# A change to a kernel

A Trainium2 kernel in Tile. Each change is traced through the code before it is run; then its result is given, and at the end why.

## The inputs

From the reference program:

~~~python
D_MODEL = 1024
BATCH = 1
SEQ = 1024
DEPTH = 1
HEAD_DIM = 64
D_ATTN = D_MODEL // 2
D_RWKV = D_MODEL - D_ATTN
D_MIX = D_ATTN + D_RWKV
N_ATTN_HEADS = D_ATTN // HEAD_DIM
N_RWKV_HEADS = D_RWKV // HEAD_DIM
DILATED_BRANCHES = ((128, 1), (512, 4), (2048, 16))
Q_BLOCK = 128
LORA_DECAY = 32
LORA_AAA = 32
LORA_MV = 32
LORA_GATE = 96
D_FF = 4 * D_MODEL
NORM_EPS = 1e-6
GN_EPS = 64e-5
N_SHIFT = 3 * D_RWKV + LORA_DECAY + LORA_AAA + LORA_GATE
N_COLS_FIRST = 3 * D_ATTN + N_SHIFT
N_COLS_REST = N_COLS_FIRST + LORA_MV
kernel_name = "hybrid_dilated_attn_rwkv7_sandwich"
_drawn_inputs = setup_inputs
def setup_inputs(seed: int = 0) -> dict:
    key = jax.random.key(seed)
    ks = iter(jax.random.split(key, 40))
    f32 = jnp.float32
    nrm = lambda shape, scale: jax.random.normal(next(ks), shape, f32) * scale
    gain = lambda shape: 1.0 + nrm(shape, 0.05)
    L1 = DEPTH - 1
    return {
        "x": nrm((BATCH, SEQ, D_MODEL), 1.0),
        "norm_mix_pre": gain((DEPTH, D_MODEL)),
        "norm_mix_post": gain((DEPTH, D_MODEL)),
        "norm_ffn_pre": gain((DEPTH, D_MODEL)),
        "norm_ffn_post": gain((DEPTH, D_MODEL)),
        "w_in_first": nrm((D_MODEL, N_COLS_FIRST), D_MODEL ** -0.5),
        "w_in_rest": nrm((L1, D_MODEL, N_COLS_REST), D_MODEL ** -0.5),
        "mu_shift": jax.random.uniform(next(ks), (DEPTH, N_SHIFT), f32),
        "mu_shift_mv": jax.random.uniform(next(ks), (L1, LORA_MV), f32),
        "attn_out_gain": gain((DEPTH, D_ATTN)),
        "decay_w0": jax.random.uniform(next(ks), (DEPTH, D_RWKV), f32, -5.0, 0.0),
        "decay_up": nrm((DEPTH, LORA_DECAY, D_RWKV), 0.5 * LORA_DECAY ** -0.5),
        "aaa_a0": nrm((DEPTH, D_RWKV), 0.1),
        "aaa_up": nrm((DEPTH, LORA_AAA, D_RWKV), 0.5 * LORA_AAA ** -0.5),
        "mv_v0": nrm((L1, D_RWKV), 0.5),
        "mv_up": nrm((L1, LORA_MV, D_RWKV), 0.5 * LORA_MV ** -0.5),
        "gate_up": nrm((DEPTH, LORA_GATE, D_RWKV), LORA_GATE ** -0.5),
        "k_k": 0.85 + nrm((DEPTH, D_RWKV), 0.1),
        "k_a": 1.0 + nrm((DEPTH, D_RWKV), 0.1),
        "r_k": nrm((DEPTH, N_RWKV_HEADS, HEAD_DIM), 0.1),
        "gn_w": gain((DEPTH, D_RWKV)),
        "gn_b": nrm((DEPTH, D_RWKV), 0.02),
        "w_out": nrm((DEPTH, D_MIX, D_MODEL), D_MIX ** -0.5),
        "w_ffn_up": nrm((DEPTH, D_MODEL, D_FF), D_MODEL ** -0.5),
        "w_ffn_down": nrm((DEPTH, D_FF, D_MODEL), D_FF ** -0.5),
    }
def setup_inputs(seed=0):
    import zlib
    import numpy as np
    out = dict(_drawn_inputs(seed))
    spreads = {}
    factors = {'decay_up': 5.252, 'aaa_a0': 3.836, 'gn_w': 3.302, 'gn_b': 8.0}
    for name, (base, spread) in spreads.items():
        noise = np.random.default_rng([zlib.crc32(name.encode()), seed]).standard_normal(out[name].shape)
        drawn = base * np.exp(spread * noise) if base else spread * noise
        out[name] = __import__('jax').numpy.asarray(drawn.astype(out[name].dtype))
    for name, factor in factors.items():
        out[name] = (out[name] * factor).astype(out[name].dtype)
    return out
~~~

## The kernel

This version passes the check below. Parts that the changes do not touch are left out, as marked.

~~~python
# ... lines 1 to 4 stand in the diff
from concourse import mybir
F32 = mybir.dt.float32
F32R = mybir.dt.float32r
I32 = mybir.dt.int32
AF = mybir.ActivationFunctionType
OP = mybir.AluOpType
AX = mybir.AxisListType
PSUM = bass.MemoryType.PSUM
DRAM = bass.MemoryType.DRAM
P = 128
S = 1024
D = 1024
KB = D // P
NH = 8
DH = 64
CH = 64
DFF = 4 * D
NORM_EPS = 1e-6
GN_EPS = 64e-5
MAGIC = 0x5F3759DF
DECAY = 0.5 * math.exp(-0.5)
NEG = 1e30
XG = (0, 1, 0, 1, 1, 0, 1, 0)
# ... lines 28 to 34 stand in the diff
    dbg = dbg or {}
    def mm(o, lhsT, rhs, start=True, stop=True):
        return PE.matmul(o, lhsT, rhs, start=start, stop=stop, skip_group_check=True)
    def mm3(o, lh, ll, rh, rl, start, stop):
        mm(o, lh, rh, start, False)
        mm(o, ll, rh, False, False)
        mm(o, lh, rl, False, stop)
    with (
        tc.tile_pool(name="const", bufs=1) as cp,
        tc.tile_pool(name="stage", bufs=2) as stg,
        tc.tile_pool(name="small", bufs=2) as sm,
        tc.tile_pool(name="psum", bufs=2, space=PSUM) as ps,
        tc.tile_pool(name="dram", bufs=1, space=DRAM) as dp,
    ):
        c = cp.tile([P, CC_N], F32, name="cst")
# ... lines 50 to 56 stand in the diff
            m = sm.tile([P, 64], F32, name=f"rsm_{nm}", tag="rsm" + tg)[:p, :n]
            V.tensor_scalar(ti, xin.bitcast(I32), 1, None, op0=OP.logical_shift_right)
            V.tensor_scalar(y.bitcast(I32), ti, -1, MAGIC, op0=OP.mult, op1=OP.add)
            for _ in range(3):
                V.tensor_tensor(m, y, y, OP.mult)
                V.scalar_tensor_tensor(m, m, -0.5, xin, OP.mult, OP.mult)
                V.scalar_tensor_tensor(y, m, 1.5, y, OP.add, OP.mult)
# ... lines 64 to 67 left out
        def rstd1(y, ssum, nm):
            sq_, v_, m = (sm.tile([P, 1], F32, name=f"r1{c_}_{nm}", tag="r1" + c_, bufs=4) for c_ in "svm")
            A.activation(sq_, ssum, AF.Sqrt, scale=1.0 / D, bias=eps)
            V.tensor_scalar(v_, ssum, -0.5 / D, -0.5 * NORM_EPS, op0=OP.mult, op1=OP.add)
            V.reciprocal(y, sq_)
            V.tensor_tensor(m, y, y, OP.mult)
            V.tensor_tensor(m, m, v_, OP.mult)
            V.scalar_tensor_tensor(y, m, 1.5, y, OP.add, OP.mult)
        r_d = dp.tile([S, 512], F32, name="r_d")
        a_d = dp.tile([S, 512], F32, name="a_d")
        g_d = dp.tile([S, 512], F32, name="g_d")
# ... lines 79 to 84 stand in the diff
        hpool = left.__enter__()
        hT = hpool.tile([P, 2, KB, S], F32R, name="hT", tag="big")
        ev_ctx = tc.tile_pool(name="ev", bufs=2)
        evp = ev_ctx.__enter__()
        def gcopy(dst, src):
            G.tensor_scalar(dst, src, 1.0, 0.0, op0=OP.mult, op1=OP.add)
        def load_w(src, nm):
            raw = stg.tile([P, KB, P], F32, name=f"wr_{nm}", tag="wr")
            nc.sync.dma_start(raw, src)
            hi = stg.tile([P, KB, P], F32R, name=f"wh_{nm}", tag="wh")
            lo = stg.tile([P, KB, P], F32R, name=f"wl_{nm}", tag="wl")
            A.activation(hi, raw, AF.Copy)
            return raw, hi, lo
        wslab = lambda i: win[i].rearrange("p (k m) -> p k m", k=KB)
        def proj_mm(nm, hf, hi, lo):
            pz = ps.tile([P, 512], F32, name=f"z_{nm}_{hf}", tag="z")
            ts = slice(hf * 512, hf * 512 + 512)
            for k in range(KB):
                mm3(pz, hi[:, k, :], lo[:, k, :], hT[:, 0, k, ts], hT[:, 1, k, ts], k == 0, k == KB - 1)
            return pz
        def proj(nm, blk, evac):
            raw, hi, lo = load_w(wslab(blk), nm)
# ... lines 107 to 114 left out
        with tc.tile_pool(name="xin", bufs=1, side="right") as xp:
# ... lines 116 to 118 left out
            one = l0.tile([1, P], F32, name="one")
# ... lines 120 to 124 left out
            def norm_x(t):
                xt, tt = xs[t], slice(t * P, (t + 1) * P)
                sq = xp.tile([P, D], mybir.dt.bfloat16, name=f"xsq{t}", tag="sq")
# ... lines 128 to 136 left out
                for q in range(2):
                    tag = ("w", "w") if t % 2 == 0 else ("a", "b")
                    pt = ps.tile([P, 4, P], F32, name=f"xT{t}_{q}", tag=tag[q], bufs=2 if tag[q] == "w" else 1)
# ... lines 140 to 238 left out
        ka2 = cp.tile([P, 8], F32, name="ka2")
        V.tensor_scalar(ka2[:, 0:4], pr[:, PC_KA:PC_KA + 4], 0.5, None, op0=OP.mult)
        V.tensor_scalar(ka2[:, 4:8], pr[:, PC_KA:PC_KA + 4], -0.5, 1.0, op0=OP.mult, op1=OP.add)
        mk32 = cp.tile([P, 64], I32, name="mk32")
        V.tensor_copy(mk32, c[:, CC_MK32:CC_MK32 + 64])
        with tc.tile_pool(name="lora", bufs=1, side="right") as lp:
# ... lines 245 to 260 left out
            V.scalar_tensor_tensor(sg[0:32], z2[:, 0:S], pr[0:32, PC_MUL + 1:PC_MUL + 2], sg[0:32], OP.mult, OP.add)
            A.activation(sg[0:32], sg[0:32], AF.Tanh, scale=0.5)
            A.activation(sg[64:128], zl[64:128], AF.Tanh, scale=0.5)
            V.tensor_scalar(sg[0:32], sg[0:32], 0.5, 0.5, op0=OP.mult, op1=OP.add)
            V.tensor_scalar(sg[64:128], sg[64:128], 0.5, 0.5, op0=OP.mult, op1=OP.add)
            sgh = lp.tile([P, S], F32R, name="sgh")
            sgl = lp.tile([P, S], F32R, name="sgl")
            A.activation(sgh, sg, AF.Copy)
            V.tensor_tensor(sgl, sg, sgh.bitcast(F32), OP.subtract)
            for t in range(8):
                pg = ps.tile([P, 512], F32, name=f"g{t}", tag="w")
                tt = slice(t * P, (t + 1) * P)
                mm3(pg, sgh[:, tt], sgl[:, tt], gh, gl, True, True)
                go = lp.tile([P, 512], F32, name=f"go{t}", tag="go", bufs=2)
                A.activation(go, pg, AF.Copy)
                nc.scalar.dma_start(g_d[t * P:(t + 1) * P, :], go)
        l0_ctx.__exit__(None, None, None)
        rk_ctx = tc.tile_pool(name="rwkv", bufs=1, side="right")
        rp = rk_ctx.__enter__()
        def d_full(d, h):
            v = d[h * 8:h * 8 + 8]
            return bass.AP(tensor=v.tensor, offset=v.offset, ap=[[64, 64], [4160, 8], [1, 64]])
# ... lines 283 to 400 stand in the diff
                V.tensor_tensor(t, Gt[:, i, i + 1:].unsqueeze(1).to_broadcast([64, nj, nk]),
# ... lines 402 to 516 stand in the diff
                zt_ = evp.tile([P, 512], F32, name=f"ev_{nm}_{hf}", tag="ev", bufs=3)
                if shift:
                    zb = evp.tile([P, 513], F32, name=f"eb_{nm}_{hf}", tag="eb")
                    if hf == 0:
                        G.memset(zb[:, 0:1], 0.0)
                    else:
                        gcopy(zb[:, 0:1], last[0][:, 512:513])
                    last[0] = zb
                    A.activation(zb[:, 1:513], pz, AF.Copy, scale=pr[:, PC_MU + i:PC_MU + i + 1])
                    A.activation(zt_, pz, AF.Copy, scale=mu1[:, i:i + 1])
# ... lines 527 to 552 stand in the diff
        evp = ev_ctx.__enter__()
        w2_ctx = tc.tile_pool(name="w2", bufs=4, side="right")
        w2p = w2_ctx.__enter__()
        at_ctx = tc.tile_pool(name="attn", bufs=2, side="right")
        ap_ = at_ctx.__enter__()
        stripT = ap_.tile([P, S], F32, name="stripT", bufs=1)
        nc.sync.dma_start(stripT, strip)
        def attn_pair(p):
            QS, KH, KL = [], [], []
            for h in range(2):
                qr = ap_.tile([P, S], F32, name=f"qr{p}_{h}", tag="raw")
                for d in range(2):
                    nc.sync.dma_start(qr[own[d]], zs_d[12 + p, h * 64:h * 64 + 64, :])
                qs = ap_.tile([P, S], F32R, name=f"qs{p}_{h}", tag="qs")
                G.tensor_scalar(qs, qr, -0.125, 0.0, op0=OP.mult, op1=OP.add)
                V.scalar_tensor_tensor(qs[64:128], qr[64:128], -0.125, qs[64:128].bitcast(F32), OP.mult, OP.subtract)
                QS.append(qs)
            for h in range(2):
                kr = ap_.tile([P, S], F32, name=f"kr{p}_{h}", tag="raw")
                for d in range(2):
                    nc.sync.dma_start(kr[own[d]], zs_d[16 + p, h * 64:h * 64 + 64, :])
# ... lines 574 to 582 left out
            for q in range(2):
                pt = ps.tile([P, 4, P], F32, name=f"vt{p}_{q}", tag="y", bufs=1)
# ... lines 585 to 590 left out
            def av(po, i, ii, PTs):
# ... lines 592 to 594 left out
            for qg in range(2):
                po = ps.tile([P, 4, P], F32, name=f"po{p}_{qg}", tag="b", bufs=1)
                for ii in range(4):
# ... lines 598 to 600 left out
                    for h in range(2):
# ... lines 602 to 604 left out
                        for k in range(nbk):
                            lo, hi = 512 * k, min(w, 512 * k + 512)
# ... lines 607 to 616 left out
                        for k in range(nbk):
                            nb_ = min(4, i + 1 - 4 * k)
                            pt = ps.tile([P, 4, P], F32, name=f"pT{p}_{i}_{h}_{k}", tag="ac"[k], bufs=1)
# ... lines 620 to 632 left out
                pt = ps.tile([P, 4, P], F32, name=f"pot{p}_{qg}", tag="y", bufs=1)
                for ii in range(4):
                    PE.transpose(pt[:, ii], oT[:, ii], ident)
                V.reciprocal(rden[:, 4 * qg:4 * qg + 4], den[:, 4 * qg:4 * qg + 4])
                ao = ap_.tile([P, 4, 2, 64], F32, name=f"ao{p}_{qg}", tag="oT", bufs=1)
                V.tensor_tensor(ao.rearrange("p t h c -> p (t h) c"), pt.rearrange("p t (h c) -> p (t h) c", h=2),
                                rden[:, 4 * qg:4 * qg + 4].rearrange("p t h -> p (t h)").unsqueeze(2).to_broadcast([P, 8, 64]), OP.mult)
# ... lines 640 to 642 left out
        def load_wo(k, pool, tag):
# ... lines 644 to 646 left out
            if k < 4:
                ga = pr[:, PC_GATT + k:PC_GATT + k + 1]
                A.activation(w[:, 0], raw, AF.Copy, scale=ga)
                V.scalar_tensor_tensor(w[:, 1], raw, ga, w[:, 0].bitcast(F32), OP.mult, OP.subtract)
            else:
                A.activation(w[:, 0], raw, AF.Copy)
                G.tensor_tensor(w[:, 1], raw, w[:, 0].bitcast(F32), OP.subtract)
        for p in range(3):
# ... lines 655 to 661 stand in the diff
                load_wo(3 + 2 * p, w2p, "w2")
        ev_ctx.__exit__(None, None, None)
        left.__exit__(None, None, None)
        if "R" in dbg:
            nc.sync.dma_start(dbg["R"], r_d)
        mix_ctx = tc.tile_pool(name="mix", bufs=2)
# ... lines 668 to 671 left out
        nc.sync.dma_start(gpM, grow[1:2, :].to_broadcast([P, D]))
        gF = mp.tile([P, D], F32, name="gF", bufs=1)
        nc.sync.dma_start(gF, grow[2:3, :].to_broadcast([P, D]))
        BF = mybir.dt.bfloat16
        sa = cp.tile([P, 2, 8], F32, name="sa")
        def half_t(t, m, g, tag):
            pt = ps.tile([P, 4, P], F32, name=f"mxt{g}{t}", tag=tag, bufs=2 if tag in "zw" else 1)
            for j in range(4):
                PE.transpose(pt[:, j], m[:, j * P:(j + 1) * P], ident)
            mx = stg.tile([P, 2, 4, P], F32R, name=f"mx{g}{t}", tag="wh" if g == "r" else "wl")
            A.activation(mx[:, 0], pt, AF.Copy)
# ... lines 683 to 688 left out
        def half_a(t, tag):
# ... lines 690 to 692 left out
            s_ = sa[:, 0, t:t + 1]
# ... lines 694 to 704 left out
        def mix_x1(t, pm, y=None):
            tt = slice(t * P, (t + 1) * P)
            xt = mp.tile([P, D], F32, name=f"xr{t}", tag="xr", bufs=1)
            nc.sync.dma_start(xt, x[tt, :])
            st = sm.tile([P, 8], F32, name=f"st{t}", tag="st", bufs=4)
            jm = mp.tile([P, 512], BF, name=f"jm{t}", tag="jm", bufs=1)
            if y is None:
                y = mp.tile([P, D], F32, name=f"y{t}", tag="y")
                src = pm
            else:
                src = [y[:, n * 512:n * 512 + 512] for n in range(2)]
# ... lines 716 to 734 left out
        def mix_h2(t, yg):
            tt = slice(t * P, (t + 1) * P)
            for q in range(2):
                pt = ps.tile([P, 4, P], F32, name=f"h2t{t}_{q}", tag="cy"[q], bufs=1)
# ... lines 739 to 744 left out
        with tc.high_priority(offset=PRI[3]):
# ... lines 746 to 800 left out
        with tc.tile_pool(name="ffn", bufs=1) as fp:
# ... lines 802 to 804 left out
            for fb in range(NFB):
                FB = BL[fb]
                us, ws = [], []
                for j in range(FB):
                    cb = sum(BL[:fb]) + j
                    hi, lo = early[cb] if cb in early else up_w(cb)
                    u = fp.tile([P, 2, S], F32R, name=f"u{cb}", tag="u", bufs=4)
                    for hf in range(2):
                        ts = slice(hf * 512, hf * 512 + 512)
# ... lines 814 to 827 left out
                for t in range(8):
                    tt = slice(t * P, (t + 1) * P)
                    for n in range(2):
# ... lines 831 to 838 left out
                        if fb == NFB - 1:
                            if n == 0:
                                xt = stg.tile([P, D], F32, name=f"xf{t}", tag="wr")
                                nc.sync.dma_start(xt, x_d[tt, :])
                                st = sm.tile([P, 8], F32, name=f"sf{t}", tag="st", bufs=4)
# ... lines 844 to 855 left out
def host_layout(inp):
    f = lambda n: np.asarray(inp[n])
    t = {}
    t["x"] = f("x")[0]
    par = np.zeros((P, PC_N), np.float32)
    cb = lambda v: v.reshape(-1, P).T
# ... lines 862 to 869 left out
    par[:, PC_A0:PC_A0 + 4] = cb(f("aaa_a0")[0])
    par[:, PC_KK:PC_KK + 4] = cb(f("k_k")[0])
    par[:, PC_KA:PC_KA + 4] = cb(f("k_a")[0])
    par[:, PC_RK:PC_RK + 4] = cb(f("r_k")[0].reshape(-1))
    t["par"] = par
    cst = np.zeros((P, CC_N), np.float32)
# ... lines 876 to 883 stand in the diff
    cst[:, CC_MK32:CC_MK32 + 64] = np.tile(m32, (2, 1))
    d = np.arange(P)[:, None] + 896 - np.arange(1024)[None, :]
    cnt = ((d >= 0) & (d <= 128)) * 1.0 + ((d >= 0) & (d <= 512) & (d % 4 == 0)) + ((d >= 0) & (d % 16 == 0))
    t["strip"] = np.where(cnt > 0, -np.log(np.maximum(cnt, 1)), NEG).astype(np.float32)
    t["cst"] = cst
    w = f("w_in_first")
    tile_w = lambda m: m.reshape(KB, P, -1, P).transpose(2, 1, 0, 3).reshape(-1, P, KB * P)
    blocks = [tile_w(w[:, 3072:3200]), tile_w(np.tile(w[:, 3200:3232], (1, 4))), tile_w(w[:, 1536:3072]), tile_w(w[:, :1536])]
    t["win"] = np.ascontiguousarray(np.concatenate(blocks, 0))
    t["wup_lora"] = np.ascontiguousarray(np.stack([f("decay_up")[0], f("aaa_up")[0]], 1))
    t["gup"] = f("gate_up")[0]
    t["gnwb"] = np.concatenate([f("gn_w"), f("gn_b")], 0)
    t["grow"] = np.concatenate([f("norm_mix_pre"), f("norm_mix_post"), f("norm_ffn_pre"), f("norm_ffn_post")], 0)
    t["wout"] = f("w_out")[0]
    t["wup"] = np.ascontiguousarray(tile_w(f("w_ffn_up")[0]))
    t["wdown"] = f("w_ffn_down")[0]
    return t
_INS = ["x", "par", "cst", "strip", "win", "wup_lora", "gup", "gnwb", "grow", "wout", "wup", "wdown"]
def kernel(**inputs):
    import concourse.bacc as _bacc
    from concourse.bass_utils import run_bass_kernel_spmd as _run
# ... lines 905 to 907 left out
    for name in _INS:
        a = np.ascontiguousarray(t[name])
        arrays[f"in_{name}_dram"] = a
        args.append(nc.dram_tensor(f"in_{name}_dram", a.shape, mybir.dt.from_np(a.dtype), kind="ExternalInput").ap())
    args.append(nc.dram_tensor("out_0_dram", (S, D), F32, kind="ExternalOutput").ap())
# ... lines 913 to 916 left out
~~~

## The check

Each version is built for the chip and then run in the instruction-level simulator with its race detector on. The run must end, and the outputs must be finite and agree with the reference within bounds. A version can fail by a data race, a semaphore race, a deadlock, NaN or inf, wrong values, a read of memory that it has not written, or a refusal by the build. The simulator fills memory that was never written with NaN and refuses most reads of bytes that still belong to an earlier tile. Tile gives a tile its slot at its first write; tiles of one tag take their slots in the order in which the code first writes them, while other ready work may be reordered; a deadlock over slots is found when the kernel is built.

## Change 1, to the kernel above

~~~diff
--- before.py
+++ after.py
@@ -1,4 +1,5 @@
 import math
+from contextlib import nullcontext
 import numpy as np
 import concourse.bass as bass
 import concourse.tile as tile
@@ -28,7 +29,7 @@
 PRI = (300, 600, 3500, 2500)
 PC_GPRE, PC_GFFN, PC_GATT, PC_MU, PC_MUL = 0, 8, 16, 20, 32
 PC_W0, PC_A0, PC_KK, PC_KA, PC_RK, PC_N = 34, 38, 42, 46, 50, 54
-CC_ID, CC_BONE, CC_MASK, CC_MK32, CC_N = 0, 128, 130, 322, 386
+CC_ID, CC_BONE, CC_MASK, CC_MK32, CC_N = 0, 128, 130, 258, 322
 def hybrid_kernel(tc, x, par, cst, strip, win, wup_lora, gup, gnwb, grow, wout, wup, wdown, out, dbg=None):
     nc = tc.nc
     PE, V, A, G = nc.tensor, nc.vector, nc.scalar, nc.gpsimd
@@ -50,7 +51,7 @@
         pr = cp.tile([P, PC_N], F32, name="par")
         ident = c[:, CC_ID:CC_ID + 128]
         bone = c[:, CC_BONE:CC_BONE + 2]
-        mask = c[:, CC_MASK:CC_MASK + 192].rearrange("p (a t) -> p a t", a=3)
+        mask = c[:, CC_MASK:CC_MASK + 128].rearrange("p (a t) -> p a t", a=2)
         def rsqrt(y, xin, n, nm, tg=""):
             p = xin.shape[0]
             ti = sm.tile([P, 64], I32, name=f"rsi_{nm}", tag="rsi" + tg)[:p, :n]
@@ -79,6 +80,10 @@
         x_d = dp.tile([S, D], F32, name="x_d")
         t_d = dp.tile([2, 512, S], F32, name="t_d")
         zs_d = dp.tile([24, P, S], F32, name="zs_d")
+        ar_d = dp.tile([8, P, 2, 4, P], F32, name="ar_d")
+        bk_d = dp.tile([8, P, 2, 4, P], F32, name="bk_d")
+        v_d = dp.tile([S, 512], F32, name="v_d")
+        vc_d = dp.tile([S, 512], F32, name="vc_d")
         n_d = [dp.tile([16, 4160], F32, name=f"n_d{i}") for i in range(3)]
         z_d = [dp.tile([16, 4160], F32, name=f"z_d{i}") for i in range(3)]
         left = tc.tile_pool(name="hT", bufs=1)
@@ -283,118 +288,127 @@
         def d_blk(d):
             v = d[0:16]
             return bass.AP(tensor=v.tensor, offset=v.offset, ap=[[1040, 64], [64, 16], [1, 16]])
-        NC8 = 8
-        NBUF = 2
         own = (slice(0, 64), slice(64, 128))
-        def names(B, qt):
-            nm = f"{B}_{qt}"
-            def t5(name, tag=None, bufs=1):
-                return rp.tile([P, 512], F32, name=f"{name}_{nm}", tag=tag or name, bufs=bufs)
-            def t8(name, tag=None, bufs=1):
-                return rp.tile([P, NC8, 64], F32, name=f"{name}_{nm}", tag=tag or name, bufs=bufs)
-            def bank(name, tag, shape=(P, NC8, 64), bufs=1):
-                return ps.tile(list(shape), F32, name=f"{name}_{nm}", tag=tag, bufs=bufs)
-            return nm, slice(qt * 256, qt * 256 + 256), slice(2 * B * P, 2 * (B + 1) * P), t5, t8, bank
-        c3 = lambda ap: ap.rearrange("p (c t) -> p c t", c=NC8)
+        lo, hi = own
         fl = lambda ap: ap.rearrange("p a t -> p (a t)")
-        two = lambda ap: ap.rearrange("p (a t) -> p a t", a=2)
-        rows = lambda d: d.rearrange("(a p) t -> p a t", p=P)
-        slabs = lambda i, ts: zs_d[i:i + 2, :, ts].rearrange("a p t -> p a t")
-        halves = [slice(0, 256), slice(256, 512)]
-        def stage_a(B, qt):
-            nm, ts, bs, t5, t8, bank = names(B, qt)
-            col = lambda base, a: pr[:, base + 2 * B + a:base + 2 * B + a + 1]
-            cum, k_, tha, r_ = t5("cum"), t5("kz"), t5("tha"), t5("rz")
-            nc.sync.dma_start(two(cum), rows(t_d[0, bs, ts]))
-            nc.sync.dma_start(two(k_), slabs(4 + 2 * B, ts))
-            nc.sync.dma_start(two(tha), rows(t_d[1, bs, ts]))
-            nc.sync.dma_start(two(r_), slabs(2 * B, ts))
-            Pt = rp.tile([P, NC8, 65], F32, name=f"P_{nm}", tag="P")
-            G.memset(Pt[:, :, 0:1], 1.0)
-            A.activation(Pt[:, :, 1:65], c3(cum), AF.Exp, scale=-DECAY)
-            A.activation(cum, cum, AF.Exp, scale=DECAY)
-            Pi = cum
-            Pc = sm.tile([P, NC8], F32, name=f"Pc_{nm}", tag="Pc", bufs=4)
-            G.tensor_scalar(Pc, Pt[:, :, 64], 1.0, 0.0, op0=OP.mult, op1=OP.add)
-            sq = t5("sq")
-            for a, hv in enumerate(halves):
-                A.activation(sq[:, hv], k_[:, hv], AF.Square, scale=col(PC_KK, a))
-            pst = bank("pst", "a", (P, 512))
-            for t in range(4):
-                mm(pst[:, 2 * t:2 * t + 2], sq[:, t * P:(t + 1) * P], bone)
-            n1 = sm.tile([P, 8], F32, name=f"n1_{nm}", tag="n1")
-            n2 = sm.tile([P, 8], F32, name=f"n2_{nm}", tag="n2")
-            V.tensor_scalar(n1, pst[:, 0:8], 1e-24, None, op0=OP.max)
-            rsqrt(n2, n1, 8, f"kk{nm}", "k")
-            nb = t5("nb", "sq")
-            V.tensor_copy(nb.rearrange("p (a c) -> p a c", c=64), n2.unsqueeze(2).to_broadcast([P, 8, 64]))
-            pn = bank("pn", "a", (P, 512))
-            for t in range(4):
-                PE.transpose(pn[:, t * P:(t + 1) * P], nb[:, t * P:(t + 1) * P], ident)
-            kk = t5("kk")
-            for a, hv in enumerate(halves):
-                V.scalar_tensor_tensor(kk[:, hv], k_[:, hv], col(PC_KK, a), pn[:, hv], OP.mult, OP.mult)
-            AM = rp.tile([P, NC8, 3, 64], F32, name=f"AM_{nm}", tag="AM", bufs=3)
-            K3 = rp.tile([P, NC8, 3, 64], F32, name=f"K3_{nm}", tag="K3")
-            G.tensor_tensor(AM[:, :, 1, :], c3(r_), Pt[:, :, 1:65], OP.mult)
-            V.tensor_tensor(AM[0:64, :, 0, :], c3(kk)[0:64], Pt[0:64, :, 0:64], OP.mult)
-            G.tensor_tensor(AM[64:128, :, 2, :], c3(kk)[64:128], Pt[64:128, :, 0:64], OP.mult)
-            b2 = t5("b2", "sq")
-            V.scalar_tensor_tensor(b2, tha, 1.0, kk, OP.add, OP.mult)
-            V.tensor_tensor(K3[0:64, :, 0, :], c3(b2)[0:64], c3(Pi)[0:64], OP.mult)
-            V.tensor_tensor(K3[64:128, :, 2, :], c3(b2)[64:128], c3(Pi)[64:128], OP.mult)
-            km = tha
-            for a, hv in enumerate(halves):
-                b = 2 * B + a
-                V.tensor_scalar(km[:, hv], tha[:, hv], ka2[:, b:b + 1], ka2[:, 4 + b:5 + b], op0=OP.mult, op1=OP.add)
-            V.tensor_tensor(km, km, k_, OP.mult)
-            V.tensor_tensor(K3[:, :, 1, :], c3(km), c3(Pi), OP.mult)
-            RBK = rp.tile([P, 2, NC8, 64], F32, name=f"RBK_{nm}", tag="RBK", bufs=3)
-            N = t8("N", bufs=2)
-            mb = lambda i, sl: mask[sl, i:i + 1, :].to_broadcast([sl.stop - sl.start, 4, 64])
-            lo, hi, al = own[0], own[1], slice(0, 128)
-            for g in range(2):
-                cs = slice(4 * g, 4 * g + 4)
-                p0, p1 = (ps.tile([P, 4, P], F32, name=f"p{h}_{nm}_{g}", tag="w") for h in range(2))
-                for i in range(4):
-                    cc = 4 * g + i
-                    mm(p0[:, i], fl(K3[lo, cc, 0:2]), fl(AM[lo, cc, 0:2]))
-                    mm(p1[:, i], fl(K3[hi, cc, 1:3]), fl(AM[hi, cc, 1:3]))
-                V.tensor_tensor(N[lo, cs], p0[lo, :, 0:64], mb(2, lo), OP.mult)
-                V.tensor_tensor(N[hi, cs], p1[hi, :, 64:128], mb(2, hi), OP.mult)
-                V.tensor_tensor(AM[hi, cs, 0, :], p0[hi, :, 0:64], mb(1, hi), OP.mult)
-                V.tensor_tensor(AM[lo, cs, 2, :], p1[lo, :, 64:128], mb(1, lo), OP.mult)
-                V.tensor_tensor(RBK[:, 0, cs], p0[:, :, 64:128], mb(0, al), OP.mult)
-                V.tensor_tensor(RBK[:, 1, cs], p1[:, :, 0:64], mb(0, al), OP.mult)
-            nd = n_d[(4 * B + qt) % 3]
+        c8 = lambda ap: ap.rearrange("p (c t) -> p c t", t=64)
+        bc = lambda ap, n: ap.unsqueeze(2).to_broadcast([ap.shape[0], ap.shape[1], n])
+        PcL = rp.tile([64, 16, 4, 2], F32, name="PcL")
+        BON = rp.tile([P, 8, 4, 2], F32, name="BON")
+        gwb = rp.tile([P, 2, 512], F32, name="gwb")
+        for q in range(2):
+            nc.sync.dma_start(gwb[:, q], gnwb[q:q + 1, :].to_broadcast([P, 512]))
+        TRs = [rp.tile([P, 2, 4, 2, 2, 64], F32, name=f"TR{i}") for i in range(2)]
+        Zps = [rp.tile([P, 17, 64], F32, name=f"Zp{i}") for i in range(2)]
+        Rts = [rp.tile([P, 8, 64], F32, name=f"Rt{i}") for i in range(2)]
+        for i in range(2):
+            G.memset(TRs[i][hi].rearrange("p c q h s t -> p (c q h) s t")[:, :, 1, :], 0.0)
+            G.memset(Zps[i], 0.0)
+            G.memset(Rts[i], 0.0)
+        def t5(name, tag, bufs=1):
+            return rp.tile([P, 512], F32, name=name, tag=tag, bufs=bufs)
+        def bank(name, tag, shape=(P, 8, 64), bufs=1):
+            return ps.tile(list(shape), F32, name=name, tag=tag, bufs=bufs)
+        def pre_pair(p):
+            col = lambda base: pr[:, base + p:base + p + 1]
+            bs, hv = slice(p * P, (p + 1) * P), (slice(0, 512), slice(512, 1024))
+            ks = []
+            pst = bank(f"pst{p}", "a", (P, 512))
+            for f in range(2):
+                k_ = t5(f"kz{p}_{f}", "Y", 2)
+                nc.sync.dma_start(k_, zs_d[4 + p, :, hv[f]])
+                ks.append(k_)
+                sq = t5(f"sq{p}_{f}", "bv")
+                A.activation(sq, k_, AF.Square, scale=col(PC_KK))
+                for t in range(4):
+                    mm(pst[:, 8 * f + 2 * t:8 * f + 2 * t + 2], sq[:, t * P:(t + 1) * P], bone)
+            n1 = sm.tile([P, 16], F32, name=f"n1_{p}", tag="n1")
+            n2 = sm.tile([P, 16], F32, name=f"n2_{p}", tag="n2")
+            V.tensor_scalar(n1, pst[:, 0:16], 1e-24, None, op0=OP.max)
+            rsqrt(n2, n1, 16, f"kk{p}", "k")
+            for f in range(2):
+                k_ = ks[f]
+                cum, tha, r_ = t5(f"cum{p}_{f}", "W"), t5(f"tha{p}_{f}", "Z"), t5(f"rz{p}_{f}", "N", 2)
+                nc.sync.dma_start(cum, t_d[0, bs, hv[f]])
+                nc.sync.dma_start(tha, t_d[1, bs, hv[f]])
+                nc.sync.dma_start(r_, zs_d[p, :, hv[f]])
+                Pt = rp.tile([P, 8, 65], F32, name=f"P{p}_{f}", tag="P")
+                G.memset(Pt[:, :, 0:1], 1.0)
+                A.activation(Pt[:, :, 1:65], c8(cum), AF.Exp, scale=-DECAY)
+                A.activation(cum, cum, AF.Exp, scale=DECAY)
+                for h in range(2):
+                    gcopy(PcL[:, 8 * f:8 * f + 8, p, h], Pt[own[h], :, 64])
+                nb = t5(f"nb{p}_{f}", "bv")
+                V.tensor_copy(c8(nb), bc(n2[:, 8 * f:8 * f + 8], 64))
+                pn = bank(f"pn{p}_{f}", "b", (P, 512))
+                for t in range(4):
+                    PE.transpose(pn[:, t * P:(t + 1) * P], nb[:, t * P:(t + 1) * P], ident)
+                kk = t5(f"kk{p}_{f}", "gg")
+                V.scalar_tensor_tensor(kk, k_, col(PC_KK), pn, OP.mult, OP.mult)
+                km = t5(f"km{p}_{f}", "X")
+                A.activation(km, tha, AF.Identity, scale=ka2[:, p:p + 1], bias=ka2[:, 4 + p:5 + p])
+                V.tensor_tensor(km, km, k_, OP.mult)
+                ar = rp.tile([P, 8, 2, 64], F32, name=f"ar{p}_{f}", tag="HV", bufs=2)
+                bk = rp.tile([P, 8, 2, 64], F32, name=f"bk{p}_{f}", tag=("AR", "K3")[f])
+                G.tensor_tensor(ar[:, :, 1, :], c8(r_), Pt[:, :, 1:65], OP.mult)
+                V.tensor_tensor(ar[:, :, 0, :], c8(kk), Pt[:, :, 0:64], OP.mult)
+                V.scalar_tensor_tensor(tha, tha, 1.0, kk, OP.add, OP.mult)
+                V.tensor_tensor(bk[:, :, 0, :], c8(tha), c8(cum), OP.mult)
+                V.tensor_tensor(bk[:, :, 1, :], c8(km), c8(cum), OP.mult)
+                for d, src in ((ar_d, ar), (bk_d, bk)):
+                    for c_ in range(2):
+                        nc.sync.dma_start(d[4 * f:4 * f + 4, :, c_, p, :].rearrange("t n m -> n t m"),
+                                          src[:, c_::2].rearrange("p t s m -> p t (s m)"))
+                V.scalar_tensor_tensor(r_, r_, col(PC_RK), km, OP.mult, OP.mult)
+                pb = bank(f"pb{p}_{f}", "a", (P, 512))
+                for t in range(4):
+                    mm(pb[:, 2 * t:2 * t + 2], r_[:, t * P:(t + 1) * P], bone)
+                V.tensor_copy(BON[:, 4 * f:4 * f + 4, p, :], pb[:, 0:8].rearrange("p (t h) -> p t h", h=2))
+        def stage_a(n, after):
+            ar = rp.tile([P, 2, 4, 2, 64], F32, name=f"AR{n}", tag="AR")
+            k3 = rp.tile([P, 2, 4, 2, 64], F32, name=f"K3{n}", tag="K3")
+            fm = lambda t: t.rearrange("p c q s m -> p (c q s m)")
+            nc.sync.dma_start(fm(ar), ar_d[n].rearrange("n c q m -> n (c q m)"))
+            nc.sync.dma_start(fm(k3), bk_d[n].rearrange("n c q m -> n (c q m)"))
+            T1 = rp.tile([P, 2, 4, 2, 2, 64], F32, name=f"T1_{n}", tag="T1", bufs=2)
+            T2 = TRs[n % 2]
+            N = rp.tile([P, 8, 64], F32, name=f"N{n}", tag="N", bufs=2)
+            for c_ in range(2):
+                pp = [bank(f"p{h}_{n}_{c_}", "w", (P, 4, 2, 64), 2) for h in range(2)]
+                with tc.issue_after(after) if after is not None else nullcontext():
+                  for q in range(4):
+                    for h in range(2):
+                        mm(pp[h][:, q], k3[own[h], c_, q].rearrange("p s m -> p (s m)"), ar[own[h], c_, q].rearrange("p s m -> p (s m)"))
+                for h in range(2):
+                    V.tensor_tensor(T1[:, c_, :, h], pp[h], mask.unsqueeze(1).to_broadcast([P, 4, 2, 64]), OP.mult)
+            nd = n_d[n % 3]
             for h in range(2):
-                nc.sync.dma_start(d_full(nd, h), N[own[h]])
-            for a, hv in enumerate(halves):
-                V.scalar_tensor_tensor(r_[:, hv], r_[:, hv], col(PC_RK, a), km[:, hv], OP.mult, OP.mult)
-            bon = sm.tile([P, 8], F32, name=f"bon_{nm}", tag="bon", bufs=4)
-            pb = bank("pb", "a", (P, 512))
-            for t in range(4):
-                mm(pb[:, 2 * t:2 * t + 2], r_[:, t * P:(t + 1) * P], bone)
-            V.tensor_copy(bon, pb[:, 0:8])
-            TK = rp.tile([P, 2, NC8, 64], F32, name=f"TK_{nm}", tag="TK", bufs=3)
+                src = T1[lo, :, :, h, 0, :].rearrange("p c q m -> p (c q) m")
+                nc.sync.dma_start(d_full(nd, h), src)
+                nc.sync.dma_start(N[own[h]], src)
+            flat = lambda t: t.rearrange("p c q h s m -> p (c q h) s m")
+            A.activation(flat(T2[lo])[:, :, 1, :], flat(T1[lo])[:, :, 1, :], AF.Copy)
             for h in range(2):
-                pt = bank(f"ptk{h}", "a")
-                for cc in range(NC8):
-                    PE.transpose(pt[:, cc], fl(K3[own[h], cc, h:h + 2]), ident[own[h], own[h]])
-                A.activation(TK[:, h], pt, AF.Copy)
-            return dict(AM=AM, RBK=RBK, N=N, TK=TK, bon=bon, Pc=Pc)
-        def stage_b(B, qt, st):
-            nm, ts, bs, t5, t8, bank = names(B, qt)
+                nc.sync.dma_start(T1[lo, :, :, h].rearrange("p c q s m -> p (c q) (s m)"),
+                                  ar_d[n, own[h]].rearrange("n c q m -> n (c q) m"))
+            for c_ in range(2):
+                pt = bank(f"ptk{n}_{c_}", "a", (P, 4, 2, 64))
+                for q in range(4):
+                    for h in range(2):
+                        PE.transpose(pt[:, q, h], k3[own[h], c_, q].rearrange("p s m -> p (s m)"), ident[own[h], own[h]])
+                A.activation(T2[:, c_, :, :, 0, :].rearrange("p q h m -> p (q h) m"), pt.rearrange("p q h m -> p (q h) m"), AF.Copy)
+            return dict(T1=T1, T2=T2, N=N)
+        def stage_b(n, st):
             N = st["N"]
-            nd, zd = n_d[(4 * B + qt) % 3], z_d[(4 * B + qt) % 3]
-            Gt = rp.tile([64, 16, 16], F32, name=f"G_{nm}", tag="G", bufs=2)
+            nd, zd = n_d[n % 3], z_d[n % 3]
+            Gt = rp.tile([64, 16, 16], F32, name=f"G{n}", tag="G", bufs=2)
             nc.sync.dma_start(Gt, d_blk(nd))
-            Zt = rp.tile([64, 16, 16], F32, name=f"Zt_{nm}", tag="Zt")
+            Zt = rp.tile([64, 16, 16], F32, name=f"Zt{n}", tag="Zt")
             G.memset(Zt, 0.0)
             Zf, Gf = fl(Zt), fl(Gt)
             G.memset(Zf[:, 0:256:17], 1.0)
             V.tensor_copy(Zf[:, 1:255:17], Gf[:, 1:255:17])
-            tmp = rp.tile([64, 256], F32, name=f"tmp_{nm}", tag="tmp")
+            tmp = rp.tile([64, 256], F32, name=f"tmp{n}", tag="tmp")
             for i in range(13, -1, -1):
                 nj, nk = 14 - i, 15 - i
                 t = tmp[:, :nj * nk].rearrange("p (j k) -> p j k", j=nj)
@@ -402,115 +416,105 @@
                                 Zt[:, i + 1:, i + 2:].rearrange("p k j -> p j k"), OP.mult)
                 V.tensor_reduce(Zt[:, i, i + 2:], t, axis=AX.X, op=OP.add)
             nc.sync.dma_start(d_blk(zd), Zt)
-            Z = t8("Z", bufs=2)
+            Z = rp.tile([P, 8, 64], F32, name=f"Z{n}", tag="Z")
             for h in range(2):
                 nc.sync.dma_start(Z[own[h]], d_full(zd, h))
-            X, W = t8("X"), t8("W")
+            X = rp.tile([P, 8, 64], F32, name=f"X{n}", tag="X")
+            W = rp.tile([P, 8, 64], F32, name=f"W{n}", tag="W")
             V.transpose(fl(X), fl(Z))
-            pu = bank("qu1", "b")
-            for cc in range(NC8):
+            pu = bank(f"qu1_{n}", "b")
+            for cc in range(8):
                 for h in (0, 64):
                     mm(pu[h:h + 64, cc], N[h:h + 64, cc], X[h:h + 64, cc])
             A.activation(W, pu, AF.Copy)
-            pu = bank("qu2", "b")
-            for cc in range(NC8):
+            pu = bank(f"qu2_{n}", "b")
+            for cc in range(8):
                 for h in (0, 64):
                     mm(pu[h:h + 64, cc], W[h:h + 64, cc], Z[h:h + 64, cc])
-            V.copy_predicated(Z, mk32.unsqueeze(1).to_broadcast([P, NC8, 64]), pu)
+            V.copy_predicated(Z, mk32.unsqueeze(1).to_broadcast([P, 8, 64]), pu)
             V.transpose(fl(X), fl(Z))
-            pu = bank("qu3", "b", (P, NC8, 32))
-            for cc in range(NC8):
+            pu = bank(f"qu3_{n}", "b", (P, 8, 32))
+            for cc in range(8):
                 for h in (0, 64):
                     mm(pu[h + 32:h + 64, cc], N[h:h + 32, cc, 32:64], X[h:h + 32, cc, 0:32])
             for h in (0, 64):
                 A.activation(W[h + 32:h + 64, :, 0:32], pu[h + 32:h + 64], AF.Copy)
-            pu = bank("qu4", "b", (P, NC8, 32))
-            for cc in range(NC8):
+            pu = bank(f"qu4_{n}", "b", (P, 8, 32))
+            for cc in range(8):
                 for h in (0, 64):
                     mm(pu[h:h + 32, cc], W[h + 32:h + 64, cc, 0:32], Z[h + 32:h + 64, cc, 32:64])
-            for h in (0, 64):
-                A.activation(Z[h:h + 32, :, 32:64], pu[h:h + 32], AF.Copy)
-            st["Z"] = Z
-        def stage_c(B, qt, st, prev):
-            nm, ts, bs, t5, t8, bank = names(B, qt)
-            AM, RBK, TK, Z, bon, Pc = (st[k] for k in ("AM", "RBK", "TK", "Z", "bon", "Pc"))
-            v_ = t5("vz")
-            nc.sync.dma_start(two(v_), slabs(8 + 2 * B, ts))
-            HV = rp.tile([P, 2, NC8, 64], F32, name=f"HV_{nm}", tag="HV")
-            VU = rp.tile([P, 2, NC8, 64], F32, name=f"VU_{nm}", tag="VU")
-            pv = bank("pv", "y", (P, 4, 2, 64))
+            Zp = Zps[n % 2]
+            zv = Zp[:, 0:16].rearrange("p (c h) m -> p c h m", h=2)
+            for h in range(2):
+                A.activation(zv[lo, :, h, :], Z[own[h]], AF.Copy, scale=-0.5)
+            for h in range(2):
+                A.activation(zv[0:32, :, h, 32:64], pu[64 * h:64 * h + 32], AF.Copy, scale=-0.5)
+            st["Zp"] = Zp
+        def stage_c(n, st, HV, nHV):
+            T1, T2, Zp = st["T1"], st["T2"], st["Zp"]
+            VU = rp.tile([P, 2, 8, 64], F32, name=f"VU{n}", tag="VU")
+            Y = t5(f"Y{n}", "Y", 2)
+            for c_ in range(2):
+                tt = slice(n * P + 64 * c_, n * P + 64 * c_ + 64)
+                nc.sync.dma_start(fl(VU[hi, c_]), vc_d[tt, :])
+            for c_ in range(2):
+                O = bank(f"O{n}_{c_}", "c")
+                for i in range(8):
+                    mm(O[:, i], T1[:, c_, i // 2, i % 2].rearrange("p s m -> p (s m)"), HV[:, c_, i], i == 0, False)
+                Rt = Rts[c_]
+                A.activation(Rt[lo], O[lo], AF.Copy)
+                HX = rp.tile([64, 8, 64], F32, name=f"HX{n}_{c_}", tag="HX")
+                G.tensor_tensor(HX, HV[lo, c_], Rt[lo], OP.subtract)
+                U = bank(f"U{n}_{c_}", "y")
+                for i in range(8):
+                    mm(U[:, i], fl(Zp[:, 8 * c_ + i:8 * c_ + i + 2]), Rt[:, i])
+                A.activation(VU[lo, c_], U[lo], AF.Copy)
+                for i in range(8):
+                    ends[n] = mm(O[:, i], T2[:, c_, i // 2, i % 2].rearrange("p s m -> p (s m)"), VU[:, c_, i], False, True).ins
+                A.activation(c8(Y)[own[c_]], O[hi], AF.Copy)
+                if n == 7 and c_ == 1:
+                    break
+                dst = HV[lo, 1] if c_ == 0 else nHV[lo, 0]
+                V.tensor_tensor(HX, O[lo], HX, OP.add)
+                V.tensor_tensor(dst, HX, bc(PcL[:, 2 * n + c_].rearrange("p q h -> p (q h)"), 64), OP.mult)
+            ts = slice(n * P, (n + 1) * P)
+            ysq = t5(f"ysq{n}", "ysq")
+            A.activation(ysq, Y, AF.Square)
+            vr = sm.tile([P, 8], F32, name=f"vr{n}", tag="vr")
+            rs = sm.tile([P, 8], F32, name=f"rs{n}", tag="rs")
+            V.tensor_reduce(vr, c8(ysq), axis=AX.X, op=OP.add)
+            V.tensor_scalar(vr, vr, 1.0 / DH, GN_EPS, op0=OP.mult, op1=OP.add)
+            rsqrt(rs, vr, 8, f"gn{n}", "g")
+            bv, gg = t5(f"bv{n}", "bv"), t5(f"gg{n}", "gg")
+            nc.sync.dma_start(bv, v_d[ts, :])
+            nc.sync.dma_start(gg, g_d[ts, :])
+            V.tensor_tensor(c8(bv), c8(bv), bc(BON[:, n].rearrange("p q h -> p (q h)"), 64), OP.mult)
+            G.tensor_tensor(bv, bv, gwb[:, 1], OP.add)
+            V.tensor_tensor(c8(Y), c8(Y), bc(rs, 64), OP.mult)
+            G.tensor_tensor(Y, Y, gwb[:, 0], OP.mult)
+            V.tensor_tensor(Y, Y, bv, OP.add)
+            G.tensor_tensor(Y, Y, gg, OP.mult)
+            nc.sync.dma_start(r_d[ts, :], Y)
+        def new_HV(n):
+            HV = rp.tile([P, 2, 8, 64], F32, name=f"HV{n}", tag="HV", bufs=2)
+            for c_ in range(2):
+                tt = slice(n * P + 64 * c_, n * P + 64 * c_ + 64)
+                nc.sync.dma_start(fl(HV[hi, c_]), vc_d[tt, :])
+            return HV
+        def v_out(p, hf, zt_):
+            pv = bank(f"pv{p}_{hf}", "y")
             for t in range(4):
-                PE.transpose(fl(pv[:, t]), v_[:, t * P:(t + 1) * P], ident)
-            mv = sm.tile([P, 4, 2], F32, name=f"mv_{nm}", tag="mv")
-            V.tensor_reduce(fl(mv), pv.rearrange("p t h c -> p (t h) c"), axis=AX.X, op=OP.add)
-            V.tensor_scalar(fl(mv), fl(mv), 1.0 / DH, None, op0=OP.mult)
-            bv = rp.tile([P, 2, 2 * P], F32, name=f"bv_{nm}", tag="bv")
-            for a in range(2):
-                V.tensor_tensor(bv[:, :, a * P:(a + 1) * P].rearrange("p t (h c) -> p t h c", h=2), pv[:, 2 * a:2 * a + 2],
-                                bon[:, 4 * a:4 * a + 4].rearrange("p (t h) -> p t h", h=2).unsqueeze(3).to_broadcast([P, 2, 2, 64]), OP.mult)
-            for q in range(2):
-                for h in range(2):
-                    V.tensor_tensor(HV[own[1 - h], h, q::2, :], pv[own[q], :, h, :],
-                                    mv[own[q], :, h:h + 1].to_broadcast([64, 4, 64]), OP.subtract)
-            A.activation(VU[64:128, 0], HV[64:128, 0], AF.Copy)
-            A.activation(VU[0:64, 1], HV[0:64, 1], AF.Copy)
-            for h in range(2):
-                if prev is None:
-                    G.memset(HV[own[h], h, 0:8:4, :], 0.0)
-                else:
-                    A.activation(HV[own[h], h, 0:8:4, :], prev[own[h]], AF.Copy)
-            nxt = rp.tile([P, 2, 64], F32, name=f"Hn_{nm}", tag="Hn", bufs=2) if qt < 3 else None
-            for ci in range(4):
-                pc = ps.tile([P, 3, 2, 64], F32, name=f"pc_{nm}_{ci}", tag="c", bufs=1)
-                cs = [(a, h, 4 * a + ci) for a in range(2) for h in range(2)]
-                for a, h, cc in cs:
-                    mm(pc[own[h], 0, a], AM[:, cc, 2 * h, :], HV[:, h, cc, :])
-                Rt = sm.tile([P, 2, 64], F32, name=f"R_{nm}_{ci}", tag="R")
-                A.activation(Rt, pc[:, 0], AF.Copy)
-                for a, h, cc in cs:
-                    lastmm = mm(pc[own[h], 1, a], Z[own[h], cc], Rt[own[h], a])
-                V.tensor_scalar(VU[own[0], 0, ci:8:4, :], pc[own[0], 1], -0.5, None, op0=OP.mult)
-                A.activation(VU[own[1], 1, ci:8:4, :], pc[own[1], 1], AF.Copy, scale=-0.5)
-                if ci == 3 and qt == 3:
-                    break
-                for a, h, cc in cs:
-                    mm(pc[own[h], 2, a], TK[:, h, cc, :], VU[:, h, cc, :])
-                HP = sm.tile([P, 2, 64], F32, name=f"HP_{nm}_{ci}", tag="HP")
-                for a, h, cc in cs:
-                    hs = own[h]
-                    A.activation(HP[hs, a], HV[hs, h, cc, :], AF.Copy, scale=Pc[hs, cc:cc + 1])
-                    dst = nxt[hs, a] if ci == 3 else HV[hs, h, cc + 1, :]
-                    V.scalar_tensor_tensor(dst, pc[hs, 2, a], Pc[hs, cc:cc + 1], HP[hs, a], OP.mult, OP.add)
-            py = [ps.tile([P, 4, 64], F32, name=f"py{h}_{nm}", tag="w") for h in range(2)]
-            with tc.issue_after(lastmm.ins):
-                for cc in range(NC8):
-                    o = own[cc % 2]
-                    for h in range(2):
-                        mm(py[h][o, cc // 2], RBK[:, h, cc, :], VU[:, h, cc, :], True, False)
-                        mm(py[h][o, cc // 2], AM[own[h], cc, 1, :], HV[own[h], h, cc, :], False, True)
-            ysq = rp.tile([P, 2, 4, 64], F32, name=f"ysq_{nm}", tag="ysq")
-            for h in range(2):
-                A.activation(ysq[:, h], py[h], AF.Square)
-            vr = sm.tile([P, 8], F32, name=f"vr_{nm}", tag="vr")
-            rs = sm.tile([P, 8], F32, name=f"rs_{nm}", tag="rs")
-            V.tensor_reduce(vr, ysq.rearrange("p h t c -> p (h t) c"), axis=AX.X, op=OP.add)
-            V.tensor_scalar(vr, vr, 1.0 / DH, GN_EPS, op0=OP.mult, op1=OP.add)
-            rsqrt(rs, vr, 8, f"gn{nm}", "g")
-            yo = rp.tile([P, 2, 2 * P], F32, name=f"yo_{nm}", tag="yo")
-            for h in range(2):
-                V.tensor_tensor(yo.rearrange("p t (a c) -> p a t c", a=2)[:, :, :, own[h]], py[h].rearrange("p (a t) c -> p a t c", a=2),
-                                rs[:, 4 * h:4 * h + 4].rearrange("p (a t) -> p a t", a=2).unsqueeze(3).to_broadcast([P, 2, 2, 64]), OP.mult)
-            gg = rp.tile([P, 2, 2 * P], F32, name=f"gg_{nm}", tag="gg")
-            nc.sync.dma_start(gg, g_d[ts, bs].rearrange("(t p) c -> p t c", p=P))
-            gn = rp.tile([P, 2, 2 * P], F32, name=f"gn_{nm}", tag="gn")
-            for q in range(2):
-                nc.sync.dma_start(gn[:, q], gnwb[q:q + 1, bs].to_broadcast([P, 2 * P]))
-            G.tensor_tensor(yo, yo, gn[:, 0].unsqueeze(1).to_broadcast([P, 2, 2 * P]), OP.mult)
-            G.tensor_tensor(bv, bv, gn[:, 1].unsqueeze(1).to_broadcast([P, 2, 2 * P]), OP.add)
-            V.tensor_tensor(yo, yo, bv, OP.add)
-            G.tensor_tensor(yo, yo, gg, OP.mult)
-            nc.sync.dma_start(r_d[ts, bs].rearrange("(t p) c -> p t c", p=P), yo)
-            return nxt
+                PE.transpose(fl(pv[:, 2 * t:2 * t + 2]), zt_[:, t * P:(t + 1) * P], ident)
+            mv = sm.tile([P, 8], F32, name=f"mv{p}_{hf}", tag="mv")
+            V.tensor_reduce(mv, pv, axis=AX.X, op=OP.add)
+            V.tensor_scalar(mv, mv, 1.0 / DH, None, op0=OP.mult)
+            vt = evp.tile([P, 512], F32, name=f"vt{p}_{hf}", tag="ev", bufs=3)
+            vc = evp.tile([P, 512], F32, name=f"vc{p}_{hf}", tag="ev", bufs=3)
+            A.activation(c8(vt), pv, AF.Copy)
+            V.tensor_tensor(c8(vc), pv, bc(mv, 64), OP.subtract)
+            for d, src in ((v_d, vt), (vc_d, vc)):
+                nc.sync.dma_start(d[hf * 512:hf * 512 + 512, p * P:(p + 1) * P].rearrange("(t q) m -> q t m", q=P),
+                                  src.rearrange("p (t m) -> p t m", t=4))
         def proj_spill(nm, i, shift):
             last = [None]
             def ev(hf, pz):
@@ -527,26 +531,41 @@
                     G.tensor_tensor(zt_, zt_, zb[:, 0:512], OP.add)
                 else:
                     A.activation(zt_, pz, AF.Copy)
-                nc.sync.dma_start(zs_d[i, :, hf * 512:hf * 512 + 512], zt_)
+                if 8 <= i < 12:
+                    v_out(i - 8, hf, zt_)
+                else:
+                    nc.sync.dma_start(zs_d[i, :, hf * 512:hf * 512 + 512], zt_)
             proj(nm, 2 + i, ev)
-        inproj = [(f"{n}{b}", 4 * j + b, True) for B in range(2) for j, n in ((1, "k"), (0, "r"), (2, "v")) for b in (2 * B, 2 * B + 1)]
-        inproj += [(f"{n}{p}", 12 + 4 * j + p, False) for p in range(4) for j, n in ((0, "aq"), (1, "ak"), (2, "av"))]
-        units = [(B, qt) for B in range(2) for qt in range(4)]
-        state, H = {}, None
-        for u in inproj[:4]:
-            proj_spill(*u)
+        for p in range(4):
+            proj_spill(f"k{p}", 4 + p, True)
+            proj_spill(f"r{p}", p, True)
+            if p > 0:
+                with tc.high_priority(offset=PRI[0]):
+                    pre_pair(p - 1)
+        filler = [(f"v{p}", 8 + p, True) for p in range(4)]
+        filler += [(f"{n}{p}", 12 + 4 * j + p, False) for p in range(4) for j, n in ((0, "aq"), (1, "ak"), (2, "av"))]
+        with tc.high_priority(offset=PRI[0]):
+            pre_pair(3)
+        state, HV, done, ends = {}, None, 0, {}
         for n in range(10):
+            if 0 <= n - 2 < 8:
+                with tc.high_priority(offset=PRI[2]):
+                    if HV is None:
+                        HV = new_HV(0)
+                        G.memset(HV[lo, 0], 0.0)
+                    nHV = new_HV(n - 1) if n - 1 < 8 else None
+                    stage_c(n - 2, state.pop(n - 2), HV, nHV)
+                    HV = nHV
             if n < 8:
                 with tc.high_priority(offset=PRI[0]):
-                    state[n] = stage_a(*units[n])
+                    state[n] = stage_a(n, ends.get(n - 2))
             if 0 <= n - 1 < 8:
                 with tc.high_priority(offset=PRI[1]):
-                    stage_b(*units[n - 1], state[n - 1])
-            if 0 <= n - 2 < 8:
-                with tc.high_priority(offset=PRI[2]):
-                    H = stage_c(*units[n - 2], state.pop(n - 2), H)
-            for u in inproj[3 * n + 4:min(3 * n + 7, 18)]:
+                    stage_b(n - 1, state[n - 1])
+            for u in filler[done:done + (4 if n == 0 else 1)]:
                 proj_spill(*u)
+            done += 4 if n == 0 else 1
+        left_over = filler[done:]
         rk_ctx.__exit__(None, None, None)
         ev_ctx.__exit__(None, None, None)
         ev_ctx = tc.tile_pool(name="ev2", bufs=2)
@@ -655,7 +674,7 @@
             with tc.high_priority(offset=PRI[3]):
                 attn_pair(p)
             if p == 0:
-                for u in inproj[18:]:
+                for u in left_over:
                     proj_spill(*u)
             else:
                 load_wo(2 + 2 * p, w2p, "w2")
@@ -876,8 +895,8 @@
     cst[:, CC_ID:CC_ID + 128] = np.eye(P)
     cst[:, CC_BONE:CC_BONE + 2] = np.kron(np.eye(2), np.ones((64, 1)))
     s_, t_ = np.meshgrid(np.arange(64), np.arange(64), indexing="ij")
-    m3 = np.stack([(s_ <= t_) * 1.0, (s_ < t_) * 1.0, (s_ < t_) * -0.5], 1)
-    cst[:, CC_MASK:CC_MASK + 192] = np.tile(m3, (2, 1, 1)).reshape(P, 192)
+    m2 = [np.stack([(s_ < t_) * f, (s_ <= t_) * 1.0], 1) for f in (-0.5, 1.0)]
+    cst[:, CC_MASK:CC_MASK + 128] = np.concatenate(m2, 0).reshape(P, 128)
     m32 = np.zeros((64, 64))
     m32[0:16, 16:32] = 1
     m32[32:48, 48:64] = 1
~~~

### Trace

1. Hunks in order.
- The `nullcontext` import is added.
- `CC_MASK` shrinks to 128 columns, with `CC_MK32`=258 and `CC_N`=322.
- `mask` becomes [P,2,64].
- DRAM tiles `ar_d`, `bk_d`, `v_d`, `vc_d` are added.
- RWKV block: new persistent `PcL`, `BON`, `gwb`, `TRs`, `Zps`, `Rts`. New `pre_pair` uses PSUM tags a, b. New `stage_a` uses w, a.
- `stage_b` (tag b) ends by writing `Zps[n % 2]`. `stage_c` uses c, y. `new_HV` uses tag HV, and `v_out` uses y, ev.
- `proj_spill` sends slabs 8 to 11 to `v_out`, and the driver loop is reordered.
- `left_over` replaces `inproj[18:]`.
- The host builds `m2`.

2. Constants. 130+128=258 and 258+64=322, so the offsets agree. `m2` gives rows 0-63 the pair (-0.5 strict, inclusive) and rows 64-127 the pair (strict, inclusive).

3. Space.
- PSUM: z 2, w 2, a, b, c, y make 8 banks. Every new tile holds 512 fp32 per partition, one bank.
- Pool `rwkv`, new, in KiB per partition: PcL 0.5, BON 0.25, gwb 4, TR 16, Zp 8.5, Rt 4, Y 4, bv 2, W 2, Z 2, N 4, P 2, gg 2, X 2, HV 8, AR 4, K3 4, T1 16, G 2, Zt 1, tmp 1, VU 4, HX 2, ysq 2. That is about 97.3.
- The old tags sum to about 99, so the pool shrinks.

4. Who writes before the first read?
- `pre_pair(p)` reads `zs_d[4 + p]` and `zs_d[p]`, spilled earlier in the `p` loop.
- `ar_d` and `bk_d` are filled for t=4f..4f+3, both `c_` and all four p before `stage_a(0)`.
- `vc_d` and `v_d` come from `filler[0:4]` at n=0 and are first read at n=2.
- `TRs[hi]` s=1 is memset, s=0 comes from `pt`, and `T2[lo]` s=1 comes from the copy of `T1[lo]`.
- `Zp` slot 16, `Zp[hi]` and `Rt[hi]` stay at their memset zeros.
- `HV[lo, 0]` is memset at n=2 and later written as `nHV[lo, 0]`. `HV[lo, 1]` is `dst` at c_=0.
- `done` ends at 4+9=13, so `left_over` is aq3, ak3, av3, which pairs 0 to 2 do not need.
- The writes to `t_d` and the filling of `z_d` outside the diagonal blocks are left out.
No printed read lacks a writer.

5. Slots: can a tag wait on a reader traced later?
- T1 (2 slots): at n=2, `stage_c(0)` is traced before `stage_a(2)`, so `T1_0` frees. At n=7, `stage_c(5)` precedes `T1_7` in the same way.
- N (2 slots): N0 is read by `stage_b(0)` at n=1, and N2 arrives at n=2.
- HV (2 slots): HV0 and HV1 exist at n=2, HV2 comes at n=3 after `stage_c(0)`, and at n=9 `nHV` is None, matched by the `break`.
- Y in `pre_pair` holds `ks[0]` and `ks[1]`, exactly 2.
- ev (3 slots) holds `zt_`, `vt`, `vc`.
- Tag a runs `pst`, `pb`, `pb`, each drained before the next.
- `issue_after(ends[n-2])` points backwards in trace order.
No cycle forms.

6. Written-bits in `O`. `mm(O[:, i], ..., i == 0, False)` writes 128 partitions. Trip i=0 clears the bank's bits and writes columns 0-63. Trips 1 to 7 find clear bits and overwrite columns 64 to 511. `U` is in bank y, so its starts leave bank c alone. The second pass with `start=False` adds everywhere. The Trainium skill, "PSUM — Partial Sum Buffer", describes this first-matmul-only idiom for disjoint columns and allows a synchronised read in mid-group, which covers `A.activation(Rt[lo], O[lo])`. ScalarE on `O[hi]` and VectorE on `O[lo]` are two engines on one tile, which Tile serialises.

7. Values.
- `T1` rows lo are `ar` for head h and rows hi are masked k·ar. With `HV` = (H, V), `O[lo]` = R and `O[hi]` = rH + RK·V.
- The `Zp` slot is 2(4c_+q)+h = 8c_+i, matching `Zp[:, 8 * c_ + i:...]`. For c_=1, i=7 the slots are 15 and 16.
- The second pass adds BᵀU+KᵀV on lo and RB·U on hi.
- `HX` = H−R, so `O[lo]`+`HX` = H+ΔH, scaled by `PcL[:, 2 * n + c_]`, whose chunk index 8f+c agrees.
- The -0.5 moved from the evacuation of U into `Zp`, once.
The algebra reproduces the old recurrence.

8. Operand legality.
- GpSimd touches only SBUF, among others `HX`, `HV`, `Rt`, `Pt`, `bv`, `Y`.
- Every VectorE instruction in the changed code takes at most one PSUM input, and its SBUF inputs start on partition 0.
- `gcopy(PcL[...], Pt[own[1], :, 64])` moves partitions 64-127 to 0-63 on GpSimd. The ScalarE copies into `zv[lo]` and `c8(Y)[own[0]]` shift by 64 too.
- Whether the build accepts these shifts, the Trainium skill does not say. They remain an open risk.

9. Row tiles on TensorE, the matmuls. In `stage_a`, `mm(pp[h][:, q], k3[own[h], ...], ar[own[h], ...])` alternates row tile 0 and row tile 64, but `pp[0]` and `pp[1]` are two live tiles of tag w, hence two banks. In `stage_b` the two row tiles share `pu` but write `pu[h:...]` with h=0 or 64, which are different quadrants. Both cases are closed by their output indices.

10. Row tiles on TensorE, the transposes. The old code allocated `pt = bank(f"ptk{h}", "a")` inside the loop over h, so an evacuation stood between the heads. The new code allocates one `pt = bank(f"ptk{n}_{c_}", "a", (P, 4, 2, 64))` per `c_` and runs `PE.transpose(pt[:, q, h], k3[own[h], c_, q]..., ident[own[h], own[h]])` with h innermost.
- n=0, c_=0, q=0, h=0: operands on partitions 0-63, output on partitions 0-127, bytes 0-255 of bank a.
- q=0, h=1: operands on partitions 64-127, output on partitions 0-127, bytes 256-511 of the same bank.
- q=3, h=1: bytes 1792-2047, the eighth transpose.

Does anything separate neighbours? The columns are disjoint, so there is no data dependency. Both are TensorE instructions, to which Tile gives queue order only. The `issue_after` block covers only the `pp` matmuls. The wait that came with the per-head tile is gone.

The Trainium skill, "TensorE: Matmul & The Clock Gate", states that a transpose is a matmul, that the row tile follows the operands' start partition, and that matmuls in distinct row groups run concurrently, starting about 4 ns apart. Ordered starts and ends therefore still overlap. The PSUM page cited in step 6 adds that different row tiles may not access one bank together, that software must synchronise them, and that such writes of one tiling mode to one bank and quadrant raise the collision error. Here all four quadrants of bank a are shared: a PSUM bank conflict, first in `stage_a(0)`.

11. Weighing. Space, slots, written-bits, first reads and algebra close in steps 3 to 7. The partition shifts of step 8 are a possible refusal, with no printed rule against them. The conflict of step 10 follows from the printed lines on every schedule, in each of the 16 `pt` tiles, before any RWKV result reaches the output. The forecast is that the build succeeds and the race detector stops at the transposes into `ptk0_0`.

Verdict before the run: it fails with a data race (chance of passing: 22 in 100).

### Result

The version failed with a data race.

~~~text
PsumBankConflict: PSUM bank conflict (core 0): PE WRITE(ptk0_0_1771) and the earlier PE WRITE(ptk0_0_1771) both use PSUM bank 4, partitions 0-31, and nothing orders them: the earlier instruction is PE instruction #858 and engine PE is only synchronized with PE instructions through #826. PSUM collision: two Tensor Engine matmuls from different row tiles (stationary operands at SBUF partitions 0 and 64, tiling mode 64x128) write the same PSUM bank quadrant (partitions 0-127 and 0-127) without ordering. The PE array runs different row tiles of one tiling mode concurrently; on trn2 this is NRT error 1004 (PSUM_COLLISION) at 4 or more fp32 columns per matmul and silently wrong sums at 1-2 columns.
Prior Instruction I-1772 :  PE Matmult out=[dt.float32@ptk0_0_1771_set:[[512, 128], [1, 64]]] in=[dt.float32@cst_69_set:[[322, 64], [1, 64]], dt.float32@K30_1735_set:[[1024, 64], [1, 128]]] start_tensor_calc=True stop_tensor_calc=True is_transpose=True tile_size=(64, 128) tile_position=(0, 0) 
Current Instruction I-1773 :  PE Matmult out=[dt.float32@ptk0_0_1771_set+64:[[512, 128], [1, 64]]] in=[dt.float32@cst_69_set+20672:[[322, 64], [1, 64]], dt.float32@K30_1735_set+65536:[[1024, 64], [1, 128]]] start_tensor_calc=True stop_tensor_calc=True is_transpose=True tile_size=(64, 128) tile_position=(64, 0) 
~~~

## Trying a fix

Step 10 found it: `ptk0_0` takes instruction I-1772 with `K30` at partition 0, `tile_position=(0, 0)`, then I-1773 with `tile_position=(64, 0)` one 64-column block on, in PSUM bank 4. A repair has to put an evacuation between the two row tiles; one `pt` per head supplies it.

~~~diff
--- before.py
+++ after.py
@@ -392,10 +392,10 @@
                 nc.sync.dma_start(T1[lo, :, :, h].rearrange("p c q s m -> p (c q) (s m)"),
                                   ar_d[n, own[h]].rearrange("n c q m -> n (c q) m"))
-            for c_ in range(2):
-                pt = bank(f"ptk{n}_{c_}", "a", (P, 4, 2, 64))
-                for q in range(4):
-                    for h in range(2):
-                        PE.transpose(pt[:, q, h], k3[own[h], c_, q].rearrange("p s m -> p (s m)"), ident[own[h], own[h]])
-                A.activation(T2[:, c_, :, :, 0, :].rearrange("p q h m -> p (q h) m"), pt.rearrange("p q h m -> p (q h) m"), AF.Copy)
+            for h in range(2):
+                pt = bank(f"ptk{n}_{h}", "a")
+                for c_ in range(2):
+                    for q in range(4):
+                        PE.transpose(pt[:, 4 * c_ + q], k3[own[h], c_, q].rearrange("p s m -> p (s m)"), ident[own[h], own[h]])
+                A.activation(T2[:, :, :, h, 0, :].rearrange("p c q m -> p (c q) m"), pt, AF.Copy)
             return dict(T1=T1, T2=T2, N=N)
         def stage_b(n, st):
~~~

Each `pt` now holds eight transposes of one row tile, 8 x 64 columns, one full bank. Tag a has one slot, so head 1's first transpose waits for the ScalarE copy of head 0. The count of tiles and copies stays 16, and all of `T2[..., 0, :]` is still written: c and q merge with step 256. No space is added. The remaining risk is a later fault that this early stop hid, such as the partition shifts or values. Chance of passing: 77 in 100.

The patched version passed the check.

The run confirms the fault gone, and the check found no second one behind it; the patched version was not run on a chip. The patch cures it and keeps the merged stage. It gives up overlap between the two heads' transposes. "A repair has to put an evacuation between the two row tiles" is false: a bank per row tile would also do, as step 9 shows for `pp`. No other printed place needs mending.

## Why change 1 failed

The rule that decides the case is in the Trainium skill, "PSUM — Partial Sum Buffer": different row tiles of one tiling mode must not write one bank and quadrant together, and software must order them. Disjoint columns are no protection.

Before the change, a tile per head on a one-slot tag made head 1 wait for the copy out of head 0's tile.

A chip would be harmed: that page reports error 1004 from 4 fp32 columns per matmul, and each transpose writes 64 (not run on a chip).

The trace in hindsight. Step 10 decided it and holds: it named the tile, the first pair and the lost per-head wait. Step 9 is inexact, though its conclusion holds. The `pp` matmuls are closed by their separate tiles, not by output indices. In `stage_b`, `qu3` writes `pu[h + 32:h + 64]`, and `qu4` has its operands at partitions 32 and 96 and writes `pu[h:h + 32]`. In both, the two row tiles still write different quadrants. Step 4 rested on left-out lines for `t_d` and `z_d`, and said so. The doubt of step 8, the 64-partition shifts on GpSimd and ScalarE, is settled for the build, which accepted them. The patched version keeps those shifts, the written-bits idiom of step 6 and the shared `pu` of step 9, and passes, so the simulator accepts them; their behaviour on a chip is not run.

To carry over. When a change merges per-head matmuls or PE transposes into one PSUM tile, compare the operands' start partitions and the output quadrants of neighbouring TensorE instructions. Different row tiles of one tiling mode that write the same bank and quadrant need separate tiles, a wait or an explicit drain; disjoint columns do not protect them.
